# A change to a kernel

A Trainium2 kernel in raw Bass. Each change is traced through the code before it is run; then its result is given, and at the end why.

## The inputs

From the reference program:

~~~python
D_MODEL = 1024
BATCH = 1
SEQ = 256
DEPTH = 2
RET_HEADS = 8
RET_DK = 64
RET_DV = D_MODEL // RET_HEADS
RET_CHUNK = 128
RET_ROPE_BASE = 10000.0
ATT_HD = 64
ATT_HEADS = D_MODEL // ATT_HD
ATT_KV_HEADS = 4
WINDOW = 128
ATT_BLOCK = 128
ROPE_DIMS = ATT_HD // 4
ROPE_THETA = 500000.0
PEER_HEADS = 8
PEER_NKEYS = 128
PEER_EXPERTS = PEER_NKEYS * PEER_NKEYS
PEER_QDIM = 256
PEER_TOPK = 16
PEER_CHUNK = 128
EPS = 1e-6
NEG_INF = -1e30
kernel_name = "hybrid_retention_swa_peer_adaln"
_drawn_inputs = setup_inputs
def setup_inputs(seed: int = 0) -> dict:
    key = jax.random.key(seed)
    ks = jax.random.split(key, 18)
    D = D_MODEL
    in_w = 2 * RET_HEADS * RET_DK + 2 * RET_HEADS * RET_DV + ATT_HEADS * ATT_HD + 2 * ATT_KV_HEADS * ATT_HD + 2 * D
    nrm = jax.random.normal
    x = nrm(ks[0], (BATCH, SEQ, D), jnp.float32)
    c = nrm(ks[1], (BATCH, D), jnp.float32)
    positions = (jnp.arange(SEQ, dtype=jnp.int32)[None, :]
                 + jax.random.randint(ks[2], (BATCH, 1), 0, 1024, dtype=jnp.int32))
    ada_w = nrm(ks[3], (DEPTH, D, 6 * D), jnp.float32) * (0.2 * D ** -0.5)
    ada_b = nrm(ks[4], (DEPTH, 6 * D), jnp.float32) * 0.1
    norm1_g = 1.0 + 0.05 * nrm(ks[5], (DEPTH, D), jnp.float32)
    norm2_g = 1.0 + 0.05 * nrm(ks[6], (DEPTH, D), jnp.float32)
    w_in = nrm(ks[7], (DEPTH, D, in_w), jnp.float32) * D ** -0.5
    ret_gn_g = 1.0 + 0.05 * nrm(ks[8], (DEPTH, RET_HEADS * RET_DV), jnp.float32)
    sinks = 0.5 * nrm(ks[9], (DEPTH, ATT_HEADS), jnp.float32)
    w_out = nrm(ks[10], (DEPTH, D, D), jnp.float32) * D ** -0.5
    peer_wq = nrm(ks[11], (DEPTH, D, PEER_HEADS * PEER_QDIM), jnp.float32) * D ** -0.5
    peer_k1 = nrm(ks[12], (DEPTH, PEER_HEADS, PEER_NKEYS, PEER_QDIM // 2), jnp.float32) * (PEER_QDIM // 2) ** -0.5
    peer_k2 = nrm(ks[13], (DEPTH, PEER_HEADS, PEER_NKEYS, PEER_QDIM // 2), jnp.float32) * (PEER_QDIM // 2) ** -0.5
    peer_u = nrm(ks[14], (DEPTH, PEER_EXPERTS, D), jnp.float32) * D ** -0.5
    peer_v = nrm(ks[15], (DEPTH, PEER_EXPERTS, D), jnp.float32) * PEER_HEADS ** -0.5
    final_g = 1.0 + 0.05 * nrm(ks[16], (D,), jnp.float32)
    return {"x": x, "c": c, "positions": positions, "ada_w": ada_w, "ada_b": ada_b,
            "norm1_g": norm1_g, "norm2_g": norm2_g, "w_in": w_in, "ret_gn_g": ret_gn_g,
            "sinks": sinks, "w_out": w_out, "peer_wq": peer_wq, "peer_k1": peer_k1,
            "peer_k2": peer_k2, "peer_u": peer_u, "peer_v": peer_v, "final_g": final_g}
def setup_inputs(seed=0):
    import zlib
    import numpy as np
    out = dict(_drawn_inputs(seed))
    spreads = {}
    factors = {'norm1_g': 5.647, 'norm2_g': 5.557, 'ret_gn_g': 8.0, 'sinks': 32.762}
    for name, (base, spread) in spreads.items():
        noise = np.random.default_rng([zlib.crc32(name.encode()), seed]).standard_normal(out[name].shape)
        drawn = base * np.exp(spread * noise) if base else spread * noise
        out[name] = __import__('jax').numpy.asarray(drawn.astype(out[name].dtype))
    for name, factor in factors.items():
        out[name] = (out[name] * factor).astype(out[name].dtype)
    return out
~~~

## The kernel

This version passes the check below. Parts that the changes do not touch are left out, as marked.

~~~python
from contextlib import ExitStack
import concourse.bass as bass
import concourse.mybir as mybir
import numpy as np
F32 = mybir.dt.float32
F32R = mybir.dt.float32r
F16 = mybir.dt.float16
I32 = mybir.dt.int32
U32 = mybir.dt.uint32
U16 = mybir.dt.uint16
ALU = mybir.AluOpType
ACT = mybir.ActivationFunctionType
AX_X = mybir.AxisListType.X
ds = bass.ds
P = 128
D = 1024
SEQ = 256
DEPTH = 2
EPS = 1e-6
KC = D // P
TB = SEQ // P
RH, RDK, RDV = 8, 64, 128
# ... lines 23 to 25 left out
LOW_AT = 4
PH, NKEYS, TOPK = 8, 128, 16
# ... lines 28 to 31 left out
C_RQ, C_RK, C_RV, C_AQ, C_AK, C_AV, C_GB, C_GA, C_RG = 0, 4, 8, 16, 24, 26, 28, 36, 44
V_HALF = 512
N_WIN = 52
N_ROT = 9
GA_RAW = 41
N_WOUT, N_WQ, N_U, N_V = KC, 2 * PH, NKEYS, NKEYS
B_WIN = 0
B_WOUT = B_WIN + N_WIN
B_WQ = B_WOUT + N_WOUT
B_U = B_WQ + N_WQ
B_V = B_U + N_U
N_TOKEN = C_AQ - C_RV + C_GB - C_AV
# ... lines 44 to 49 stand in the diff
SH1, SC1, G1, SH2, SC2, G2 = range(0, N_MOD, KC)
MOD_FIRST = 2 * KC
MOD_GROUP = 4
MOD_WQ = tuple(B_WQ + m for m in (1, 2, 3, 4, 5, 6, 8, 10, 12, 14))
# ... lines 54 to 85 left out
W_PJ = 0
# ... lines 87 to 90 left out
W_SQ = W_HF + KC * SEQ
# ... lines 92 to 98 left out
W_VTOK = W_MASK + 2 * P
VW = D + AKV * AHD
W_S1 = W_VTOK + TB * VW
assert W_PT1 + AH * 2 * P == W_MASK and W_S1 + AH * 2 * P <= NKEYS * SEQ
W_QT = 0
# ... lines 104 to 118 left out
LATE_U = range(81, 123)
WIDE_U = tuple(FIRST_U) + tuple(LATE_U)
# ... lines 121 to 131 stand in the diff
def unit_at(i):
    pair, half, one = i // 4, i // 2 % 2, i % 2
# ... lines 134 to 154 left out
def ge(eng, sem, value):
    if isinstance(value, int) and value <= 0:
        return
    eng.wait_ge(sem, value)
class Steps:
    def __init__(self, eng, sem):
        self.eng, self.sem, self.n, self.shift = eng, sem, 0, 0
# ... lines 162 to 165 left out
    def wait(self, value=None):
# ... lines 167 to 177 left out
def build(nc, x, c, positions, consts, decay, mask, vectors, ada, win, wout, wq, keys, u, v, u_rows, out):
    ctx = ExitStack()
    with ctx:
        def sb(name, shape, dt=F32):
            return ctx.enter_context(nc.sbuf_tensor(name, shape, dt))
# ... lines 183 to 185 left out
        xT = sb("xT", [P, KC, SEQ])
        h_both = sb("h_both", [P, 2, KC, SEQ], F32R)
        h_hi, h_lo = h_both[:, 0], h_both[:, 1]
        raw = sb("raw", [P, RING, D])
        w_hi = sb("w_hi", [P, 2, D], F32R)
        w_lo = sb("w_lo", [P, 2, D], F32R)
# ... lines 192 to 200 left out
        mod = sb("mod", [P, DEPTH, N_MOD])
        alpha = sb("alpha", [P, KC])
# ... lines 203 to 205 left out
        moment = sb("moment", [P, 4, TB * RH])
        acted = sb("acted", [P, 2, SEQ])
        iota16 = sb("iota16", [P, NKEYS, 2], F16)
        row16 = sb("row16", [P, SEQ], F16)
        neg = sb("neg", [P, N_GATE, ACT_TOK])
# ... lines 211 to 216 stand in the diff
        ident_r = p_hi[:, 0, 0:P]
        eps = con[:, K_EPS:K_EPS + 1]
# ... lines 219 to 222 left out
        def words(at, *shape):
            n = int(np.prod(shape))
            ap = big[:, at:at + n]
            if len(shape) == 1:
                return ap
            names = " ".join("abcd"[:len(shape)])
            return ap.rearrange(f"p ({names}) -> p {names}", **dict(zip("abcd", shape)))
        pj = words(W_PJ, N_WIN, SEQ)
        sq = words(W_SQ, KC, SEQ)
# ... lines 232 to 243 left out
        qt = words(W_QT, 2 * PH, SEQ)
# ... lines 245 to 259 left out
        mod_ring_wq = words(W_MOD_WQ, 2, D)
# ... lines 261 to 263 left out
        rot_tmp = words(W_ROT, 2, 2, SEQ)
# ... lines 265 to 270 stand in the diff
        small_in, vec_in, c_in, pos_in = map(sem, ("small_in", "vec_in", "c_in", "pos_in"))
        x_in = [sem(f"x_in{a}") for a in range(2)]
        act_step, vec_step, unit_step = map(sem, ("act_step", "vec_step", "unit_step"))
        sig_c, cond_ready, angles, trig_made, trig_out, trig_in = map(sem, (
# ... lines 275 to 282 left out
        keys_in = sem("keys_in")
# ... lines 284 to 289 stand in the diff
        gn_shift = sem("gn_shift")
        gn_mean, gn_sq, gn_std, gn_normed, gn_turned, gn_scaled, gates_in = map(sem, (
            "gn_mean", "gn_sq", "gn_std", "gn_normed", "gn_turned", "gn_scaled", "gates_in"))
        att_taken, mix_done = map(sem, ("att_taken", "mix_done"))
        att_scored, att_max, att_exp, att_prob, att_turned, att_copied, att_out = map(sem, (
            "att_scored", "att_max", "att_exp", "att_prob", "att_turned", "att_copied", "att_out"))
        att_masked = sem("att_masked")
        merged, mhi_ready, mlo_ready = map(sem, ("merged", "mhi_ready", "mlo_ready"))
        score_ready, score_copied = map(sem, ("score_ready", "score_copied"))
        shifted, exped, gates_ready, choice_turned, choices_ready = map(sem, (
            "shifted", "exped", "gates_ready", "choice_turned", "choices_ready"))
        hot1_ready, hot2_pool, hot2_act, hot2_dve, gate_mat, gate_used = map(sem, (
            "hot1_ready", "hot2_pool", "hot2_act", "hot2_dve", "gate_mat", "gate_used"))
        ones_ready, score_used, producted = map(sem, ("ones_ready", "score_used", "producted"))
        phi_ready, plo_ready = map(sem, ("phi_ready", "plo_ready"))
        y_done, y_low, ulow_copied, sq_paired = map(sem, ("y_done", "y_low", "ulow_copied", "sq_paired"))
        ident_ready, picks_ready, picks_spread = map(sem, ("ident_ready", "picks_ready", "picks_spread"))
        tok_turned, tok_copied, row_used, sp_gelu, sp_weighed = map(sem, (
# ... lines 308 to 310 left out
        result, stored = map(sem, ("result", "stored"))
        EV = E_ALL
# ... lines 313 to 318 stand in the diff
        @block.sync
# ... lines 320 to 326 stand in the diff
                ge(sp, mod_used, n - 1 if n >= MOD_FIRST + 2 else 0)
                sp.dma_start((mod_ring_wq if late else mod_ring1)[:, n % 2, :], ada_all[n]).then_inc(mod_in1[n % 2], 16)
            def mod_load_v(n):
                sp.wait_ge(mod_used, n - 1)
                sp.dma_start(mod_ring2[:, n % 2, :], ada_all[n]).then_inc(mod_in2[n % 2], 16)
            def swap(l, g):
                c, half = (2 * g, RDK // 2) if g < 4 else (C_AQ + 2 * (g - 4), AHD // 8)
                ge(sp, rotated, N_ROT * l + g - 1)
                sp.wait_ge(out_taken, l * EV + evicted(c + 1) + 1)
                for at in (0, half, RDK, RDK + half):
                    to = at + half if at % RDK == 0 else at - half
                    sp.dma_start(rot_tmp[to:to + half, g % 2], pj[at:at + half, c:c + 2, :]).then_inc(swap_in[g % 2], 16)
            def mods_first(g, which):
                for a in range(2):
# ... lines 341 to 343 left out
                    sp.dma_start(mod_first[:, s, :], ada[0, n]).then_inc(scale_in[g] if by_pe else mod_in0[s], 16)
            def win_first(j):
                load(lambda l, m: win[l, m], j // RING, j % RING, 0, 0)
            sp.dma_start(cond[:], c.partition_broadcast(P)).then_inc(c_in, 16)
            sp.dma_start(con[:], consts).then_inc(small_in, 16)
# ... lines 349 to 371 left out
            for l in range(DEPTH):
                base = l * N_BLOCKS
                for q, (count, src) in enumerate(srcs):
# ... lines 375 to 424 left out
                    if q == 3:
# ... lines 426 to 432 left out
                        sp.wait_ge(picks_ready, l + 1)
# ... lines 434 to 444 left out
                    if q == 1:
                        sp.wait_ge(att_out, TB * (l + 1))
                        sp.dma_start(words(W_KT, 2 * PH * NKEYS), keys[l]).then_inc(keys_in, 16)
                    base += count
            for k in range(0, KC, 2):
                sp.wait_ge(result, k + 2)
                sp.dma_start(out[:, k:k + 2, :], hf[:, k:k + 2, :]).then_inc(stored, 16)
            sp.wait_ge(stored, 16 * (KC // 2))
        @block.gpsimd
# ... lines 454 to 460 stand in the diff
                    pair_squares(2 * l)
# ... lines 462 to 484 left out
            pair_squares(2 * DEPTH)
        @block.scalar
        def _(act):
# ... lines 488 to 495 stand in the diff
            act.wait_ge(c_in, 16)
# ... lines 497 to 502 left out
            def squares(q):
                if q == 0:
                    root_table()
                for k in range(KC):
                    if q == 0:
                        if k % 4 == 0:
                            act.wait_ge(x_in[k // 4], 16)
# ... lines 510 to 528 stand in the diff
                    if q == 0 and k % 2:
                        round_hi(k, k % RING)
# ... lines 531 to 536 left out
            def take_eight(n, dst):
                act.wait_ge(block_done, n + KC)
                for a in range(KC // 2):
                    nc.scalar.copy(dst[:, 2 * a:2 * a + 2, :], bank(4 + a).rearrange("p (a t) -> p a t", a=2)).then_inc(out_taken, 2)
            for l in range(DEPTH):
                norm(2 * l, SH1, l * N_BLOCKS)
                def copy_v(f):
                    act.wait_ge(block_done, l * N_BLOCKS + C_RV + 4 * (f + 1))
                    for t in range(TB):
                        nc.scalar.copy(vtok[:, t, V_HALF * f:V_HALF * (f + 1)], bank((M, E)[f][t])).then_inc(v_copied, 1)
                def copy_av():
                    act.wait_ge(block_done, l * N_BLOCKS + C_GB)
                    nc.scalar.copy(vtok[:, :, D:VW], bank(M[1]).rearrange("p (t n) -> p t n", t=TB)).then_inc(v_copied, 1)
# ... lines 550 to 563 left out
                def normed(g):
                    if g == 0:
                        act.wait_ge(gn_shift, l + 1)
                    for i in range(4 * g, 4 * g + 4):
                        last = nc.scalar.activation(ro_tok[:, i, :], ro_tok[:, i, :], ACT.Identity,
                                                    bias=moment[:, 0, i:i + 1], scale=moment[:, 3, i:i + 1])
                    last.then_inc(gn_normed, 1)
                def scaled(g):
                    act.wait_ge(gn_turned, 4 * l + g + 1)
                    for a in range(2):
                        col = V_GN + KC * l + 2 * g + a
                        last = nc.scalar.activation(
                            ro[:, 2 * g + a, :].rearrange("p (t n) -> p t n", t=TB),
                            bank(6 + g % 2).rearrange("p (t a n) -> p a t n", t=TB, a=2)[:, a], ACT.Copy,
                            scale=vec[:, col:col + 1])
                    last.then_inc(gn_scaled, 1)
                def exps(b, g):
# ... lines 581 to 585 left out
                    for h in range(4 * g, 4 * g + 4):
                        last = nc.scalar.activation(s_att[b][:, h, 0:w], s_att[b][:, h, 0:w], ACT.Exp,
                                                    bias=sm[:, 1, h:h + 1], accum_out=sm[:, 2, h:h + 1])
                    last.then_inc(att_exp, 1)
                def copy_p(b, g):
# ... lines 591 to 594 left out
                    else:
                        o = p_t[1][:, 2 * g:2 * g + 2, :, :]
                        i_ = bank(M[g % 2]).rearrange("p (h k n) -> p h k n", h=2, k=2)
                    nc.scalar.copy(o, i_).then_inc(att_copied, 1)
                def merged_hi(g):
                    act.wait_ge(merged, 4 * l + g + 1)
                    o = h_hi[:, 2 * g:2 * g + 2, :] if g else p_hi[:]
# ... lines 602 to 613 stand in the diff
                        nc.scalar.copy(pj[:, m:m + 1, :], bank(home(m))[:, SEQ:2 * SEQ]).then_inc(wide_copied, 1)
                    elif not (C_RV <= m < C_AQ or C_AV <= m < C_GB):
                        if wide(l, m - 1):
                            act.wait_ge(out_taken, l * EV + evicted(m))
                        take(n, pj[:, m:m + 1, :], func, m)
# ... lines 619 to 629 left out
                    if at == 13:
                        nc.scalar.activation(moment[:, 3, :], moment[:, 2, :], ACT.Sqrt, bias=eps,
                                             scale=1.0 / RDV).then_inc(gn_std, 1)
# ... lines 633 to 647 left out
                    if m in (41, 42):
                        gb = pj[:, C_GB + 4 * (m - 41):C_GB + 4 * (m - 40), :]
                        act.wait_ge(out_taken, l * EV + evicted(GA_RAW))
                        nc.scalar.activation(gb, gb, ACT.Sigmoid).then_inc(gates_in, 1)
                    if m == 43:
                        ga = pj[:, C_GA:GA_RAW, :]
                        nc.scalar.activation(ga, ga, ACT.Sigmoid).then_inc(gates_in, 1)
                    if m == 47:
                        merged_hi(0)
                act.wait_ge(block_done, l * N_BLOCKS + N_WIN)
# ... lines 658 to 664 stand in the diff
                        root_table()
                norm(2 * l + 1, SH2, l * N_BLOCKS + B_WQ)
                def copy_scores(pair):
                    for g in (2 * pair, 2 * pair + 1):
                        act.wait_ge(score_ready, 8 * l + g + 1)
                        unit = PH * (g % 2) + 2 * pair
                        nc.scalar.copy(score[:, unit:unit + 2, :],
# ... lines 672 to 679 stand in the diff
                    lo, hi = M_PROD + 4 * g, min(M_PROD + 4 * g + 4, N_U)
                    nc.scalar.copy(acts[:, lo:hi, :].rearrange("p m (h t) -> p (m h) t", h=2),
                                   ones[:, 0:DENSE // 2].unsqueeze(1).broadcast_to([P, 2 * (hi - lo), DENSE // 2])
                                   ).then_inc(ones_ready, 1)
                def hot(b):
                    if b >= 2:
                        act.wait_ge(gate_mat, N_GATE * l + b - 1)
                    for t in range(ACT_TOK):
                        o = hot2[:, b % 2, POOL_TOK + t, :]
                        col = b * BATCH + POOL_TOK + t
                        nc.scalar.activation(o, iota, ACT.Square, bias=rt[:, 1, col:col + 1], scale=-1.0).then_inc(act_step, 1)
                        st.n += 1
                    st.wait()
                    for t in range(ACT_TOK):
                        o = hot2[:, b % 2, POOL_TOK + t, :]
                        col = b * BATCH + POOL_TOK + t
                        last = nc.scalar.activation(o, o, ACT.Relu, bias=rt[:, 2, col:col + 1],
                                                    scale=neg[:, b, t:t + 1])
                    last.then_inc(hot2_act, 1)
                def round_pair(m, s):
                    nc.scalar.copy(pair_hi[s][:, 0:2, 0:nd], acts[:, ds(m, 2), 0:nd]).then_inc(phi_ready, 1)
# ... lines 701 to 703 left out
                for m in range(N_U):
# ... lines 705 to 729 left out
                    if m not in WIDE_U:
                        nc.scalar.activation(o, bank(E[m % 2])[:, 0:nd], ACT.Gelu).then_inc(out_taken, 1)
                    if m == 2:
                        copy_scores(3)
                    if m in (TOK_COPY_AT, TOK_COPY_AT + 1):
# ... lines 735 to 738 left out
                        nc.scalar.copy(h_own[TAIL, 512 * half:512 * (half + 1)], bank(M[half])[TAIL]).then_inc(tok_copied, 1)
# ... lines 740 to 744 left out
                def outputs(i, end=False):
                    for j in range(RING):
                        m = RING * i + j
                        n = l * N_BLOCKS + B_V + m
# ... lines 749 to 756 stand in the diff
                nc.scalar.activation(dots, dots, ACT.Gelu).then_inc(sp_gelu, 1)
                st.loop(N_V // RING - 1, 0, outputs, first=SP_ACT_AT // RING)
                root_table()
                outputs(N_V // RING - 1, end=True)
            squares(2 * DEPTH)
            root(2 * DEPTH)
        @block.vector
        def _(dve):
            st = Steps(dve, vec_step)
            us = Steps(dve, unit_step)
# ... lines 767 to 773 stand in the diff
                nc.vector.tensor_tensor_reduce(row, row, cond[:], 1.0, 0.0, ALU.mult, ALU.add,
                                               mod_sum[:, s:s + 1]).then_inc(mod_used, 1)
                if s:
                    dve.wait_ge(mod_used, n + 1)
                    st.link(tt(mod_all[:, n - 1:n + 1], mod_sum[:, 0:2], vec[:, V_ADAB + n - 1:V_ADAB + n + 1], ALU.add))
# ... lines 779 to 813 left out
            y0, ysq, rstd = rs[:, 0, :], rs[:, 1, :], rs[:, 2, :]
# ... lines 815 to 822 left out
            def scale(k):
                return stt(hf[:, k, :], xT[:, k, :], alpha[:, k:k + 1], rstd, ALU.mult, ALU.mult)
            def h_low(q, sh, k):
                dve.wait_ge(hhi_ready, KC * q + k + 1)
                stt(h_lo[:, k, :], hf[:, k, :], mod[:, q // 2, sh + k:sh + k + 1], h_hi[:, k, :].bitcast(F32),
                    ALU.add, ALU.subtract).then_inc(h_ready, 1)
            def first_mods(g):
# ... lines 830 to 840 left out
                st.done(tt(both(mod[:, 0, :], SH1), mod_sum[:, at:at + mine].rearrange("p (w k) -> p w k", k=2),
                           both(vec, V_ADAB + SH1), ALU.add))
                if by_pe:
                    n = SC1 + 2 * g
                    dve.wait_ge(scale_made, g - PE_GROUP + 1)
# ... lines 846 to 856 stand in the diff
                        first_mods(k // 2)
                        if k == 0:
                            rstd_chain(q)
                    scale(k).then_inc(scaled_x, 1)
                    if q == 0 and k % 2:
# ... lines 862 to 871 stand in the diff
                norm(2 * l, V_N1 + KC * l, SC1, SH1, l * N_BLOCKS)
                if l:
                    dve.wait_ge(trig_in, 16 * l)
                def rotate(g):
# ... lines 876 to 885 left out
                    tt(rot_tmp[:, g % 2], rot_tmp[:, g % 2], sinb, ALU.mult).then_inc(sin_done, 1)
                    dve.wait_ge(sin_done, N_ROT * l + g + 1)
                    st.wait()
                    tt(x2, x2, rot_tmp[:, g % 2], ALU.add).then_inc(rotated, 1)
# ... lines 890 to 935 left out
                def merge(g):
# ... lines 937 to 945 left out
                    tt(h2, h2, r2, ALU.add).then_inc(merged, 1)
                def merged_lo(g):
# ... lines 948 to 950 left out
                    tt(lo2, hf[:, h2, :], hi2.bitcast(F32), ALU.subtract).then_inc(mlo_ready, 1)
# ... lines 952 to 956 left out
                def add_wide(m):
                    at = [j for j in range(N_WIN) if wide(l, j)].index(m)
                    dve.wait_ge(wide_copied, at + 1)
                    tt(pj[:, m, :], pj[:, m, :], bank(home(m))[:, 0:SEQ], ALU.add).then_inc(out_taken, 1)
                for m in range(N_WIN):
# ... lines 962 to 968 stand in the diff
                    if m in ROTATE_AT[l]:
# ... lines 970 to 997 left out
                for k in range(N_WOUT - 1):
# ... lines 999 to 1003 left out
                    if k == 4:
# ... lines 1005 to 1010 stand in the diff
                    else:
# ... lines 1012 to 1018 stand in the diff
                val = stage_w[:, 1536:1568].rearrange("p (a k) -> p a k", a=2)
# ... lines 1020 to 1037 left out
                def unit(at, j):
# ... lines 1039 to 1068 left out
                    if j == 4:
# ... lines 1070 to 1075 left out
                        us.done(tt(pick, pick, idx.unsqueeze(2).broadcast_to([P, 2, TOPK, TOPK]), ALU.mult))
                        us.wait()
                        us.done(nc.vector.tensor_reduce(res[:, 0:2, i, :], pick, AX_X, ALU.add))
# ... lines 1079 to 1085 stand in the diff
                n0 = l * N_BLOCKS + B_U
                gt = res[:, 2, :, :]
                shift_w = s0.rearrange("p (a b) -> p a b", a=UNITS)
                def hot(b):
# ... lines 1090 to 1094 left out
                    tt(hot1h[:, b % 2], pairs.unsqueeze(2).broadcast_to([P, BATCH // 2, P, 2]),
                       iota16[:].unsqueeze(1).broadcast_to([P, BATCH // 2, P, 2]), ALU.is_equal).then_inc(hot1_ready, 1)
# ... lines 1097 to 1101 left out
                def weigh(b, products):
                    if b == 0:
                        dve.wait_ge(ones_ready, (l + 1) * ((N_PROD + 3) // 4))
                        dve.wait_ge(out_taken, l * EV + E_U + M_PROD)
# ... lines 1106 to 1224 left out
                for i in range(N_V // RING - 1):
                    outputs(i)
# ... lines 1227 to 1232 stand in the diff
                for k in range(KC):
                    if k < KC - 1:
                        dve.wait_ge(y_done, (KC - 1) * l + k + 1)
                    else:
# ... lines 1237 to 1244 stand in the diff
        @block.tensor
        def _(pe):
            mm, turn = nc.tensor.matmul, nc.tensor.transpose
            def project(n, e, j, both=False, nd=SEQ, behind=2, to=None, then=None):
                s = j % 2
                pe.wait_ge(hi_ready, n + 1)
# ... lines 1251 to 1262 left out
                pe.wait_ge(lo_ready, n + 1)
# ... lines 1264 to 1278 left out
            def project_eight():
                for k in range(KC):
# ... lines 1281 to 1285 left out
                    pe.wait_ge(hi_ready, k + 1)
                    pe.wait_ge(hhi_ready, k + 1)
                    for m in range(KC):
                        part(m, w_hi, h_hi)
                    pe.wait_ge(h_ready, k + 1)
                    for m in range(KC):
                        part(m, w_hi, h_lo)
                    pe.wait_ge(lo_ready, k + 1)
# ... lines 1294 to 1301 stand in the diff
                    return mm(o[s], w_hi[:, s, P * k:P * (k + 1)], h_lo[:, k, :], start=False, stop=(k == KC - 1))
                def low_with_hi(s, k):
                    mm(o[s], w_lo[:, s, P * k:P * (k + 1)], h_hi[:, k, :], start=False, stop=False)
                pe.wait_ge(hi_ready, n + 2)
                ge(pe, out_taken, e)
                pe.wait_ge(lo_ready, n + 1)
                for k in range(KC):
                    pe.wait_ge(hhi_ready, KC * q + k + 1)
                    for s in range(2):
                        with_hi(s, k)
                    low_with_hi(0, k)
                    if k:
                        pe.wait_ge(h_ready, KC * q + k)
                        for s in range(2):
                            with_lo(s, k - 1)
                pe.wait_ge(h_ready, KC * (q + 1))
                with_lo(0, KC - 1).then_inc(block_done, 1)
                pe.wait_ge(lo_ready, n + 2)
                for k in range(KC):
                    low_with_hi(1, k)
                with_lo(1, KC - 1).then_inc(block_done, 1)
# ... lines 1323 to 1325 left out
            def project_wide(l, m, j, after_wide=True, first=FIRST_U[0], halves=0):
                s, n = j % 2, l * N_BLOCKS + B_U + m
                pe.wait_ge(hi_ready, n + 1)
                pe.wait_ge(out_taken, l * EV + E_U + m - 2)
# ... lines 1330 to 1333 left out
                pe.wait_ge(lo_ready, n + 1)
# ... lines 1335 to 1340 left out
                last.then_inc(block_done, 1)
            def stage_wide(l):
                with pe.Fori(0, (N_U1 - TOK_AT) // LONG) as i:
# ... lines 1344 to 1350 stand in the diff
            def square_sums(q):
                for k in (0, 2, 6, 4, 7):
                    if k < 6:
                        pe.wait_ge(sq_paired, 3 * (q - 1) + k // 2 + 1)
                    square_sum(q, k)
            pe.wait_ge(small_in, 16)
            for k in range(KC):
                square_sum(0, k)
# ... lines 1359 to 1365 stand in the diff
                    n = l * N_BLOCKS + m
                    s, f, q = m % 2, (m - C_RV) // 4, (m - C_RV) % 4
                    o = [bank(b) for b in (M, E)[f]]
                    def part(t, c, w, h):
                        return mm(o[t], h[:, 2 * q + c, P * t:P * (t + 1)], w[:, s, V_HALF * c:V_HALF * (c + 1)],
                                  start=(q == 0 and c == 0 and w is w_hi and h is h_hi),
                                  stop=(q == 3 and c == 1 and w is w_lo))
                    pe.wait_ge(hi_ready, n + 1)
                    for t in range(TB):
                        if l and q == 0:
                            pe.wait_ge(out_taken, l * EV + (C_RV - 1 if f else 1) + t)
# ... lines 1377 to 1379 left out
                    pe.wait_ge(lo_ready, n + 1)
# ... lines 1381 to 1383 left out
                    last.then_inc(block_done, 1)
# ... lines 1385 to 1465 left out
                def att_sum(b):
# ... lines 1467 to 1471 left out
                    for h in range(AH):
                        kv = h // (AH // AKV)
                        o = ps[AHD * (h % 2):AHD * (h % 2 + 1), (4 if b else 6) + h // 8, P * (h // 2 % 4):P * (h // 2 % 4 + 1)]
                        for kb in range(b + 1):
# ... lines 1476 to 1482 stand in the diff
                        project_av(m)
                    else:
                        if C_AQ <= m < C_AQ + 4:
                            pe.wait_ge(v_copied, V_COPIES * l + m - C_AQ + 1)
# ... lines 1487 to 1504 left out
                for k in range(N_WOUT):
# ... lines 1506 to 1516 left out
                    if close:
                        pe.wait_ge(lo_ready, n + 1)
# ... lines 1519 to 1524 left out
                    else:
# ... lines 1526 to 1528 left out
                        pe.wait_ge(lo_ready, n + 1)
                        for m in range(KC):
# ... lines 1531 to 1538 stand in the diff
                    pe.wait_ge(out_taken, l * EV + E_WQ + 4 * pair + 4)
                    for g in (2 * pair, 2 * pair + 1):
                        if g >= 2:
                            pe.wait_ge(score_copied, 8 * l + g - 1)
                        for a in range(4):
                            h, side, t = 2 * pair + a // 2, a % 2, g % 2
# ... lines 1545 to 1551 stand in the diff
                for m in range(2):
                    project(l * N_BLOCKS + B_U + m, l * EV + E_U + m, m % RING, nd=DENSE)
# ... lines 1554 to 1618 left out
                def outputs_y(i, blocks, first=False, last_ones=False):
                    for j in range(blocks):
# ... lines 1621 to 1639 left out
                        else:
# ... lines 1641 to 1644 left out
                            pe.wait_ge(lo_ready, n + 1)
                            for c in range(KC):
                                last = part_y(j, c, 2)
                        last.then_inc(block_done, 1)
# ... lines 1649 to 1661 left out
                pe.wait_ge(hi_ready, n + 1)
                pe.wait_ge(lo_ready, n + 1)
                q = 2 * l + 2
                for c in range(KC):
# ... lines 1666 to 1672 stand in the diff
    con[:, K_ONE:K_ONE + P] = 1
    con[:, K_IOTA:K_IOTA + P] = np.arange(P)
# ... lines 1675 to 1750 left out
~~~

## The check

Each version is built for the chip and then run in the instruction-level simulator with its race detector on. The run must end, and the outputs must be finite and agree with the reference within bounds. A version can fail by a data race, a semaphore race, a deadlock, NaN or inf, wrong values, a read of memory that it has not written, or a refusal by the build. The simulator fills memory that was never written with NaN and refuses most reads of bytes that still belong to an earlier tile. The race detector takes semaphore waits and drains, with what follows from them, as order. Queue order serves between TensorE's matmuls and transposes, except in the row-tile case below; on another engine it does not order a compute instruction's write after an earlier compute instruction's read, whatever the distance. It also counts as data races, when nothing orders them, two engines on one PSUM bank and 32-partition quadrant, reads included; two matmuls from different row tiles of one tiling mode into one bank and quadrant; and two Pool instructions in which different Q7 cores both read or both write the same 16 partitions, the cores being counted from each operand's start partition. A wait on an engine's compute instruction covers its earlier compute instructions. Most reads of SBUF or PSUM bytes last written under another tensor's name are refused, padding included.

## Change 1, to the kernel above

~~~diff
--- before.py
+++ after.py
@@ -44,6 +44,11 @@
 E_WIN = N_WIN - N_TOKEN
 E_WQ, E_U, E_ALL = E_WIN, E_WIN + N_WQ, E_WIN + N_WQ + N_U
 N_BLOCKS = B_V + N_V
+LIFTED = {base + s for base in (B_WQ, N_BLOCKS, N_BLOCKS + B_WQ) for s in range(2)}
+LIFT_ORDER = ((0, 0), (1, 1), (None, 2), (None, 3), (2, None), (3, None), (4, None), (5, None), (6, None), (7, None))
+LW = SEQ + 1
+SUMS_AT = 2
+PAIR_AT = 5
 RING = 4
 LONG = 16
 N_MOD = 6 * KC
@@ -121,11 +126,13 @@
 assert G_FIRST < LATE_U[0] and N_U1 % 4 == 3 and LATE_U[0] % 4 == 1 and (LATE_U[-1] + 1) % 4 == 3
 EU = (1, 6, 7, 0)
 def wide(l, m):
-    return l > 0 and (2 <= m < C_RV or C_AQ <= m < C_AV or C_GB <= m < GA_RAW)
+    return l > 0 and (4 <= m < C_RV or C_AQ <= m < C_AV or C_GB <= m < GA_RAW)
 def evicted(m):
     if m >= B_WQ:
         return E_WQ + m - B_WQ
     return m - (C_AQ - C_RV) * (m >= C_AQ) - (C_GB - C_AV) * (m >= C_GB)
+def covered(n):
+    return 3 if isinstance(n, int) and n - 1 in LIFTED else 1
 def score_heads(j):
     h = 8 * (j // 4) + 4 * (j % 2) + 2 * (j // 2 % 2)
     return h, h + 1
@@ -211,6 +218,7 @@
         cond_t = sb("cond_t", [P, KC])
         spare = sb("spare", [P, 2 * SP_PICKS + 3 * SP_STEPS])
         number16 = sb("number16", [P, TOPK], F16)
+        lift_shift = sb("lift_shift", [P, 2])
         ps = ctx.enter_context(nc.psum_tensor("ps", [P, 8, 512], F32))
         trig_dram = nc.dram_tensor("trig_scratch", [P, 4 * SEQ], F32, kind="Internal").ap()
         ident, ones, iota = (con[:, a:a + P] for a in (K_ID, K_ONE, K_IOTA))
@@ -265,6 +273,7 @@
         rs = words(W_VTOK, 3, SEQ)
         tw = [words(at, 4, SEQ) for at in (W_VTOK + 4 * SEQ, W_HF)]
         sig = words(W_S1, D)
+        lifted = words(W_S1, KC, LW)
         turned_at = words(W_S1 + D, 2, SEQ)
         raw_in = [sem(f"raw_in{s}") for s in range(RING)]
         hi_ready, lo_ready, block_done, out_taken = map(sem, ("hi_ready", "lo_ready", "block_done", "out_taken"))
@@ -284,6 +293,7 @@
         x_ready, sq_ready, ssq_ready, root_ready, scaled_x, hhi_ready, h_ready = map(sem, (
             "x_ready", "sq_ready", "ssq_ready", "root_ready", "scaled_x", "hhi_ready", "h_ready"))
         wide_copied = sem("wide_copied")
+        shift_ready, lift_ready, pair_scaled, sq_own = map(sem, ("shift_ready", "lift_ready", "pair_scaled", "sq_own"))
         swap_in = [sem(f"swap_in{s}") for s in range(2)]
         sin_done, rotated, v_copied = map(sem, ("sin_done", "rotated", "v_copied"))
         ret_scored, ret_decayed, ret_out, ret_copied = map(sem, ("ret_scored", "ret_decayed", "ret_out", "ret_copied"))
@@ -313,6 +323,11 @@
         bank = lambda b: ps[:, b, :]
         E, M, Y = (0, 1), (2, 3), (4, 5, 6, 7)
         YC = (1, 0, 2, 3, 4, 5, 6, 7)
+        def sq_wait(eng, q, k):
+            if 0 < q < 2 * DEPTH and k >= 4:
+                eng.wait_ge(sq_own, 4 * (q - 1) + k - 3)
+            else:
+                eng.wait_ge(sq_ready, (KC + 4 * (q - 1) if q else 0) + k + 1)
         def home(m):
             return (M if m < 2 or C_AQ <= m < C_AQ + 2 else E)[m % 2]
         block = ctx.enter_context(nc.Block())
@@ -320,7 +335,10 @@
         def _(sp):
             def load(src, i, j, base, l):
                 n = base + RING * i + j
-                ge(sp, lo_ready, n - RING + 1)
+                if isinstance(n, int) and n - RING in LIFTED:
+                    sp.wait_ge(block_done, n - RING + 1)
+                else:
+                    ge(sp, lo_ready, n - RING + 1)
                 sp.dma_start(raw[:, j, :], src(l, RING * i + j)).then_inc(raw_in[j], 16)
             ada_all = ada.rearrange("l n p d -> (l n) p d")
             def mod_load(n, late=False):
@@ -454,7 +472,7 @@
         def _(pool):
             def pair_squares(q):
                 for k in (0, 2, 4):
-                    pool.wait_ge(sq_ready, KC * q + k + 2)
+                    sq_wait(pool, q, k + 1)
                     nc.gpsimd.tensor_tensor(sq[:, k, :], sq[:, k, :], sq[:, k + 1, :], ALU.add).then_inc(sq_paired, 1)
             for l in range(DEPTH):
                 if l:
@@ -488,8 +506,8 @@
             st = Steps(act, act_step)
             def round_hi(n, j):
                 act.wait_ge(raw_in[j], (n - j) * (16 // RING) + 16)
-                ge(act, block_done, n - 1)
-                nc.scalar.copy(w_hi[:, j % 2, :], raw[:, j, :]).then_inc(hi_ready, 1)
+                ge(act, block_done, n - 3 if isinstance(n, int) and n - 2 in LIFTED else n - 1)
+                nc.scalar.copy(w_hi[:, j % 2, :], raw[:, j, :]).then_inc(hi_ready, covered(n))
             def take(n, dst, func, m):
                 act.wait_ge(block_done, n + 1)
                 nc.scalar.activation(dst, bank(home(m))[:, 0:SEQ], func).then_inc(out_taken, 1)
@@ -510,19 +528,39 @@
                     else:
                         act.wait_ge(x_ready, KC * (q - 1) + k + 1)
                     nc.scalar.activation(sq[:, k, :], xT[:, k, :], ACT.Square).then_inc(sq_ready, 1)
+            def lift(q, k):
+                act.wait_ge(x_ready, KC * (q - 1) + k + 1)
+                nc.scalar.activation(lifted[:, k, 0:SEQ], xT[:, k, :], ACT.Copy, scale=alpha[:, k:k + 1]).then_inc(lift_ready, 1)
+            def square_x(q, k):
+                act.wait_ge(x_ready, KC * (q - 1) + k + 1)
+                nc.scalar.activation(sq[:, k, :], xT[:, k, :], ACT.Square).then_inc(sq_ready, 1)
+            def take_pair(q, dst):
+                act.wait_ge(pair_scaled, q)
+                for s in range(2):
+                    nc.scalar.activation(dst[:, s, :], dst[:, s, :], ACT.Identity, bias=lift_shift[:, s:s + 1]
+                                         ).then_inc(out_taken, 1)
             def root(q):
                 act.wait_ge(ssq_ready, q + 1)
                 nc.scalar.activation(rs[:, 0, :], bank(E[1])[:, 0:SEQ], ACT.Abs_reciprocal_sqrt, bias=eps,
                                      scale=1.0 / D).then_inc(root_ready, 1)
             def norm(q, sh, n):
                 l = q // 2
-                squares(q)
                 if q:
-                    round_hi(n + 1, (n + 1) % RING)
+                    for a, b in LIFT_ORDER:
+                        if a is not None:
+                            lift(q, a)
+                        if b is not None:
+                            square_x(q, b)
+                        if a == 3:
+                            round_hi(n + 3, (n + 3) % RING)
+                else:
+                    squares(q)
                 root(q)
                 for k in range(KC):
                     if q == 0 and k % 2 == 0:
                         round_hi(k, k % RING)
+                    if q and k == PAIR_AT + 1:
+                        take_pair(q, qt if q % 2 else pj)
                     act.wait_ge(scaled_x, KC * q + k + 1)
                     nc.scalar.activation(h_hi[:, k, :], hf[:, k, :], ACT.Identity, bias=mod[:, l, sh + k:sh + k + 1]
                                          ).then_inc(hhi_ready, 1)
@@ -602,12 +640,12 @@
                     nc.scalar.copy(o, hf[:, 2 * g:2 * g + 2, :]).then_inc(mhi_ready, 1)
                 for m in range(N_WIN):
                     n = l * N_BLOCKS + m
-                    if l or m >= KC - 2:
+                    if m >= (2 if l else KC - 2):
                         round_hi(n + 2, (m + 2) % RING)
                     func = ACT.Copy if m < GA_RAW else ACT.Sigmoid if m < C_RG else ACT.Silu
                     if l == 0 and m == KC - 1:
                         take_eight(0, pj[:, 0:KC, :])
-                    if l == 0 and m < KC:
+                    if m < (2 if l else KC):
                         continue
                     if wide(l, m):
                         act.wait_ge(block_done, n + 1)
@@ -658,7 +696,10 @@
                 for g in (1, 2):
                     merged_hi(g)
                 for k in range(N_WOUT - 1):
-                    round_hi(l * N_BLOCKS + B_WOUT + k + 2, (k + 2) % RING)
+                    if k < N_WOUT - 2:
+                        round_hi(l * N_BLOCKS + B_WOUT + k + 2, (k + 2) % RING)
+                    else:
+                        round_hi(l * N_BLOCKS + B_WQ + 2, 2)
                     if k == 2:
                         merged_hi(3)
                     if k == 1:
@@ -672,8 +713,9 @@
                                        bank(M[g % 2]).rearrange("p (a n) -> p a n", a=2)).then_inc(score_copied, 1)
                 for m in range(N_WQ):
                     n = l * N_BLOCKS + B_WQ + m
-                    round_hi(n + 2, (m + 2) % RING)
-                    take(n, qt[:, m:m + 1, :], ACT.Copy, m)
+                    if m >= 2:
+                        round_hi(n + 2, (m + 2) % RING)
+                        take(n, qt[:, m:m + 1, :], ACT.Copy, m)
                     if m in (6, 10, 14):
                         copy_scores((m - 6) // 4)
                 def fill(g):
@@ -749,8 +791,10 @@
                         if j % 2 == 0 and not (end and j):
                             act.wait_ge(block_done, n)
                             round_pair(m + 2, 1 - j // 2)
-                        if not (end and (j == 3 or j == 2 and l == DEPTH - 1)):
+                        if not (end and j >= 2):
                             round_hi(n + 2, (j + 2) % RING)
+                        if end and j == 2 and l < DEPTH - 1:
+                            round_hi(n + 4, 2)
                 act.wait_ge(producted, (l + 1) * N_PROD)
                 st.loop(SP_ACT_AT // RING, 0, outputs)
                 act.wait_ge(row_used, 2 * SP_STEPS * l + SP_STEPS)
@@ -767,7 +811,7 @@
             tt, ts, stt = nc.vector.tensor_tensor, nc.vector.tensor_scalar, nc.vector.scalar_tensor_tensor
             def low(n, j):
                 dve.wait_ge(hi_ready, n + 1)
-                tt(w_lo[:, j % 2, :], raw[:, j, :], w_hi[:, j % 2, :].bitcast(F32), ALU.subtract).then_inc(lo_ready, 1)
+                tt(w_lo[:, j % 2, :], raw[:, j, :], w_hi[:, j % 2, :].bitcast(F32), ALU.subtract).then_inc(lo_ready, covered(n))
             mod_all = mod[:].rearrange("p l n -> p (l n)")
             def mod_block(n, row):
                 s = n % 2
@@ -846,11 +890,21 @@
                     st.done(tt(mod[:, 0, n:n + 2], bank(2 + g - PE_GROUP)[:, 0:2], vec[:, V_ADAB + n:V_ADAB + n + 2], ALU.add))
                 st.wait()
                 gains(0, V_N1, SC1, 2 * g, 2 * g + 2)
+            def shifts(q):
+                sh = SH2 if q % 2 else SH1
+                nc.vector.tensor_copy(lifted[:, :, SEQ], mod[:, q // 2, sh:sh + KC]).then_inc(shift_ready, 1)
+            def scale_pair(q, n):
+                dve.wait_ge(block_done, n + 2)
+                dst = qt if q % 2 else pj
+                tt(dst[:, 0:2, :], ps[:, M[0]:M[1] + 1, 0:SEQ], rstd.unsqueeze(1).broadcast_to([P, 2, SEQ]), ALU.mult)
+                nc.vector.tensor_copy(lift_shift[:], ps[:, M[0]:M[1] + 1, SEQ]).then_inc(pair_scaled, 1)
             def norm(q, gain, sc, sh, n):
                 l = q // 2
-                if q % 2:
-                    low(n + 1, (n + 1) % RING)
                 if q:
+                    for k in range(4, KC):
+                        tt(sq[:, k, :], xT[:, k, :], xT[:, k, :], ALU.mult).then_inc(sq_own, 1)
+                    for a in (2, 3):
+                        low(n + a, (n + a) % RING)
                     rstd_chain(q)
                 for k in range(KC):
                     if q == 0 and k % 2 == 0:
@@ -862,10 +916,10 @@
                         for a in (k - 1, k):
                             h_low(q, sh, a)
                             low(a, a % RING)
+                    if q and k == PAIR_AT:
+                        scale_pair(q, n)
                     if q and k:
                         h_low(q, sh, k - 1)
-                    if k == LOW_AT and q and q % 2 == 0:
-                        low(n + 1, (n + 1) % RING)
                 if q:
                     h_low(q, sh, KC - 1)
             for l in range(DEPTH):
@@ -962,7 +1016,7 @@
                     n = l * N_BLOCKS + m
                     if m and wide(l, m - 1):
                         add_wide(m - 1)
-                    if m >= (1 if l else KC - 1):
+                    if m >= (3 if l else KC - 1):
                         low(n + 1, (m + 1) % RING)
                     if l == 0 and m in (ANGLE_AT, ANGLE_AT + 1):
                         angle(1, m - ANGLE_AT)
@@ -1005,6 +1059,7 @@
                         merged_lo(3)
                     mod_at(B_WOUT + k)
                 gains(l, V_N2 + KC * l, SC2, 0, KC)
+                shifts(2 * l + 1)
                 for k in range(KC):
                     if k < KC - 2:
                         dve.wait_ge(mix_done, 3 * l + k // 2 + 1)
@@ -1012,7 +1067,6 @@
                         dve.wait_ge(block_done, l * N_BLOCKS + B_WQ)
                     stt(xT[:, k, :], bank(4 + k // 2)[:, SEQ * (k % 2):SEQ * (k % 2 + 1)],
                         mod[:, l, G1 + k:G1 + k + 1], xT[:, k, :], ALU.mult, ALU.add).then_inc(x_ready, 1)
-                low(l * N_BLOCKS + B_WQ, B_WQ % RING)
                 norm(2 * l + 1, V_N2 + KC * l, SC2, SH2, l * N_BLOCKS + B_WQ)
                 s0, s1, cand, cand1 = (stage_w[:, 2 * P * a:2 * P * (a + 1)] for a in range(4))
                 pick = stage_w[:, 1024:1280].bitcast(F16).rearrange("p (a b c) -> p a b c", a=2, b=TOPK)
@@ -1079,7 +1133,8 @@
                 nd = DENSE
                 nc.vector.tensor_copy(ident_r, ident).then_inc(ident_ready, 1)
                 for m in range(1, N_WQ):
-                    low(l * N_BLOCKS + B_WQ + m + 1, (B_WQ + m + 1) % RING)
+                    if m >= 3:
+                        low(l * N_BLOCKS + B_WQ + m + 1, (B_WQ + m + 1) % RING)
                     mod_at(B_WQ + m)
                     if m >= Q_FIRST:
                         unit((m - Q_FIRST) // UNIT_BLOCKS, (m - Q_FIRST) % UNIT_BLOCKS)
@@ -1227,6 +1282,7 @@
                 outputs(N_V // RING - 1, end=True)
                 if l + 1 < DEPTH:
                     gains(l + 1, V_N1 + KC * (l + 1), SC1, 0, KC)
+                    shifts(2 * l + 2)
                 else:
                     st.link(ts(alpha[:], vec[:, V_FIN:V_FIN + KC], RSTD_FACTOR, None, ALU.mult))
                 dve.wait_ge(y_low, KC * (l + 1))
@@ -1237,8 +1293,6 @@
                         dve.wait_ge(block_done, (l + 1) * N_BLOCKS)
                     to = xT[:, k, 0:nd]
                     stt(to, bank(YC[k])[:, 0:nd], mod[:, l, G2 + k:G2 + k + 1], to, ALU.mult, ALU.add).then_inc(x_ready, 1)
-                if l + 1 < DEPTH:
-                    low((l + 1) * N_BLOCKS, 0)
             rstd_chain(2 * DEPTH)
             for k in range(KC):
                 scale(k).then_inc(result, 1)
@@ -1294,8 +1348,23 @@
                     for m in range(KC):
                         last = part(m, w_lo, h_hi)
                     last.then_inc(block_done, 1)
+            def lifted_pair(q, n):
+                for s in range(2):
+                    pe.wait_ge(raw_in[s], n * (16 // RING) + 16)
+                pe.wait_ge(shift_ready, q)
+                if q % 2 == 0:
+                    pe.wait_ge(x_ready, KC * (q - 1) + M[1] + 1)
+                for k in range(KC):
+                    pe.wait_ge(lift_ready, KC * (q - 1) + k + 1)
+                    for s in range(2):
+                        last = mm(bank(M[s])[:, 0:LW], raw[:, s, P * k:P * (k + 1)], lifted[:, k, :], start=(k == 0),
+                                  stop=(k == KC - 1))
+                        if k == KC - 1:
+                            last.then_inc(block_done, 1)
+                    if k == SUMS_AT:
+                        square_sums(q)
             def project_pair(q, n, e):
-                o = [bank(home(s))[:, 0:SEQ] for s in range(2)]
+                o = [bank(E[s])[:, 0:SEQ] for s in range(2)]
                 def with_hi(s, k):
                     mm(o[s], w_hi[:, s, P * k:P * (k + 1)], h_hi[:, k, :], start=(k == 0), stop=False)
                 def with_lo(s, k):
@@ -1344,7 +1413,7 @@
                     for j in range(LONG):
                         project_wide(l, TOK_AT + LONG * i + j, TOK_AT + j)
             def square_sum(q, k):
-                pe.wait_ge(sq_ready, KC * q + k + 1)
+                sq_wait(pe, q, k)
                 last = mm(bank(E[1])[:, 0:SEQ], ones, sq[:, k, :], start=(k == 0), stop=(k == KC - 1))
                 if k == KC - 1:
                     last.then_inc(ssq_ready, 1)
@@ -1359,7 +1428,8 @@
             first_scales(PE_GROUP)
             for l in range(DEPTH):
                 if l:
-                    project_pair(2 * l, l * N_BLOCKS, l * EV)
+                    lifted_pair(2 * l, l * N_BLOCKS)
+                    project_pair(2 * l, l * N_BLOCKS + 2, l * EV)
                 else:
                     project_eight()
                 def project_v(m):
@@ -1476,7 +1546,7 @@
                             last = mm(o, vtok[:, kb, D + AHD * kv:D + AHD * (kv + 1)], p_t[b][:, h, kb, :],
                                       start=(kb == 0), stop=(kb == b))
                     last.then_inc(att_out, 1)
-                for m in range(2 if l else KC, N_WIN):
+                for m in range(4 if l else KC, N_WIN):
                     if C_RV <= m < C_AQ:
                         project_v(m)
                     elif C_AV <= m < C_GB:
@@ -1531,8 +1601,8 @@
                             last = part(m, 2)
                     last.then_inc(block_done, 1)
                 pe.wait_ge(out_taken, l * EV + E_WIN)
-                square_sums(2 * l + 1)
-                project_pair(2 * l + 1, l * N_BLOCKS + B_WQ, l * EV + E_WQ)
+                lifted_pair(2 * l + 1, l * N_BLOCKS + B_WQ)
+                project_pair(2 * l + 1, l * N_BLOCKS + B_WQ + 2, l * EV + E_WQ)
                 def scores(pair):
                     if pair == 0:
                         pe.wait_ge(keys_in, 16 * (l + 1))
@@ -1545,7 +1615,7 @@
                             last = mm(bank(M[g % 2])[:, P * a:P * (a + 1)], qt[:, 2 * h + side, P * t:P * (t + 1)],
                                       kt[:, 2 * h + side, :], start=True, stop=True)
                         last.then_inc(score_ready, 1)
-                for m in range(2, N_WQ):
+                for m in range(4, N_WQ):
                     project(l * N_BLOCKS + B_WQ + m, l * EV + E_WQ + m if m >= 4 else None, m % RING)
                     if m in (5, 9, 13):
                         scores((m - 5) // 4)
@@ -1666,7 +1736,8 @@
                     for which in range(3):
                         last = part_y(RING - 1, c, which)
                     last.then_inc(block_done if c == KC - 1 else y_done, 1)
-                square_sums(q)
+                if l + 1 == DEPTH:
+                    square_sums(q)
 def constants():
     con = np.zeros((P, K_ALL), np.float32)
     con[:, K_ID:K_ID + P] = np.eye(P)
~~~

### Trace

**Step 1. The hunks.**
- `LIFTED` names blocks 60, 61, 332, 333, 392, 393 (B_WQ=60, N_BLOCKS=332); it adds `LIFT_ORDER`, LW=257, `SUMS_AT`, `PAIR_AT`.
- `wide` starts at m=4; `covered(n)` gives +3 after a lifted pair.
- New SBUF `lift_shift` [P,2]; `lifted` is 8×257 words of `big` at W_S1.
- New semaphores `shift_ready`, `lift_ready`, `pair_scaled`, `sq_own`; helper `sq_wait`.
- SP `load`: a slot that held a lifted block waits on `block_done`.
- Pool: `pair_squares` uses `sq_wait`.
- ACT: `round_hi` changed; `lift`, `square_x`, `take_pair` added; rounding indices move in w_in, w_out, wq and the end of V.
- DVE: `shifts`, `scale_pair`, squares 4..7 into `sq`; `low` calls move.
- PE: `lifted_pair` on banks 2,3; `project_pair` on banks 0,1 for blocks n+2, n+3; `square_sums` moves inside.

**Step 2. Do the hi/lo counts still match?** For q=1, n=60. The w_out loop rounds up to block 59 at k=5, and k=6 rounds 62. Since 61 is in LIFTED, `hi_ready` goes 60→63; `norm` rounds 63, giving 64. `low(62)` waits 63 and moves `lo_ready` 60→63; `low(63)` waits 64. The wq loop resumes with `round_hi` of 64 at m=2 and `low` of 64 at m=3. At the end of V, j=2 (m=126) rounds 330+4=334, with 333 lifted: 332→335. The arithmetic holds at both transitions.

**Step 3. Are w_hi and w_lo overwritten too early?** Rounding 62 waits for `block_done` 59, so block 58, the last user of slot 0, is finished. Rounding 63 has 61 in LIFTED and waits 60, so block 59 is finished. `low` inherits this through `hi_ready`. Closed.

**Step 4. Raw slots.** `lifted_pair` waits `raw_in[s]` ≥ 60·4+16=256, the sixteenth load of slot s, which is block 60+s. Block 64's load waits `block_done` ≥ 61, if its `n` is a Python int. Were `n` a loop register, only `lo_ready` would guard it. The load loops are left out (375 to 424), so no finding rests on that.

**Step 5. Does PE hang in square_sums at k=2?** PE has by then needed lifts 0 to 2 only. It then waits for ACT squares 0..3, Pool pairs, and `sq_own`. ACT runs `LIFT_ORDER` without needing the lifted blocks; its one PE wait is `block_done` ≥ n for block n+3, already earned by the preceding projection. DVE posts `sq_own` before its `low` waits. For q=1, k=6: `sq_own` ≥ 3; k=7: ≥ 4. `sq_ready` totals 8+4·3=20 before q=4, and `sq_wait` asks 8+12+k+1 there. No cycle.

**Step 6. PSUM banks.** At q even, `x_ready` ≥ 8(q-1)+4 frees banks 1,0,2,3 (YC order). At q odd w_out sums lie in banks 4..7, and `out_taken` is awaited. The sums use bank 1; `root` reads it on ACT. `project_pair` writes bank 1 only after `hhi_ready` 8q+1, which follows `root` on ACT and, through `scaled_x`, the DVE chain. Banks 2,3 are read by `scale_pair` after `block_done` n+2; later users wait `out_taken`, raised by `take_pair` after `pair_scaled`. 257 fp32 columns are 1028 bytes, within one bank. `scale_pair` has one PSUM tensor input, which VectorE may take. No conflict.

**Step 7. Pair arithmetic and order.** Columns 0..255 hold W·(alpha·x), multiplied by `rstd`; column 256 holds W·shift, added as bias. That equals W·h. `shifts` writes column 256 before `shift_ready`; `lift` writes the rest before `lift_ready`. ACT meets `take_pair` at k=6, DVE `scale_pair` at k=5, and PE's lifted blocks need no `hhi_ready`. `take_pair` waits on the later copy, which also covers the product. These close. What else lies at W_KT and W_MOD_WQ is left out.

**Step 8. Squares on DVE.** Formerly ACT squared all of xT, waiting `x_ready` for each k. Now `norm` opens on DVE with

`for k in range(4, KC): tt(sq[:, k, :], xT[:, k, :], xT[:, k, :], ALU.mult).then_inc(sq_own, 1)`.

The producer is DVE as well: `stt(xT[:, k, :], ...).then_inc(x_ready, 1)`. For q=1 the queue reads: stt 0..5 after `mix_done`, stt 6 and 7 after `block_done` 60, then tt on xT 4, 5, 6, 7. The removed line `low(l * N_BLOCKS + B_WQ, B_WQ % RING)` stood between the two. Question: does any wait cover the stt writes before the tt reads?

The only DVE waits here are `mix_done` and `block_done`, raised by PE. PE's w_out blocks do not depend on the stt of xT; the dependence runs the other way. No `st.wait`, and no `dve.wait_ge(x_ready, ...)`, precedes the loop. At q=2 the residual loop ends with stt 7, `low` is removed there too, and the next instructions are `norm(2)`'s squares; the waits were `y_done`, `y_low` and `block_done`, again not descended from `x_ready` of k=4..7.

**Step 9. Could queue order serve?** The Trainium skill's page on VectorE perf modes says the drain between ops does not make a same-engine read after a write safe, though one intervening op removed the staleness it measured. Here three ops stand between the write and read of each k. So silicon values would likely be right, but the check takes semaphore waits and drains as order, and queue order as serving between TensorE's matmuls and transposes, except in the row-tile case. The surrounding code keeps to that: `rotate` waits `sin_done` on DVE's own product, `mod_block` waits `mod_used` on its own reduction, and ACT's `hot` calls `st.wait()` between its two loops. The new reads have no such wait.

**Step 10. Other reuse of sq by DVE.** The sq[4..7] bytes lie in `big`, and earlier readers of that region fed PE before the `block_done` that DVE awaited. That side closes on the printed lines.

**Step 11. Weighing.** Counts, banks and the deadlock question come out clean. The open point is DVE reading xT[:, 4..7] just written by DVE with nothing ordering write and read, first met at q=1 on every schedule. The residual doubt is whether the detector lets a distant same-queue read after a write stand. The expectation is a data race report on `xT` between the residual update and the new squares.

Verdict before the run: it fails with a data race (chance of passing: 35 in 100).

### Result

The version failed with a data race.

~~~text
RaceCondition: Single-core race (core 0)
READ(xT) without proper synchronization with prior op WRITE(xT) which is DVE instruction #395, but this READ is only synchronized with DVE instructions through #389.
Prior Instruction I-6662 : DVE TensorScalarPtr wait:S[mix_done]>=3 out=[dt.float32@xT_set+1024:[[2048, 128], [1, 256]]] in=[dt.float32@ps_set+3072:[[4096, 128], [1, 256]], dt.float32@mod_set+20:[[96, 128], [1, 1]], dt.float32@xT_set+1024:[[2048, 128], [1, 256]]] op0=AluOpType.mult reverse0=False op1=AluOpType.add reverse1=False apply_transpose=False is_tensor_scalar_addr=False is_scalar_tensor_tensor=True is_tensor_tensor_scan=False negate_second_output=False  update:S[x_ready]++1
Current Instruction I-6669 : DVE TensorTensor out=[dt.float32@big_set+19456:[[32768, 128], [1, 256]]] in=[dt.float32@xT_set+1024:[[2048, 128], [1, 256]], dt.float32@xT_set+1024:[[2048, 128], [1, 256]]] op=AluOpType.mult  update:S[sq_own]++1
~~~

## Trying a fix

Step 8 found it. Instruction #395 is the residual `stt` writing xT[:, 4] with `x_ready`; I-6669 squares it for `sq_own`, ordered only through #389. Each square at q=1, 2 and 3 needs its own `x_ready` count, `KC * (q - 1) + k + 1`, as ACT's `square_x` has.

~~~diff
--- before.py
+++ after.py
@@ -903,4 +903,5 @@
                 if q:
                     for k in range(4, KC):
+                        dve.wait_ge(x_ready, KC * (q - 1) + k + 1)
                         tt(sq[:, k, :], xT[:, k, :], xT[:, k, :], ALU.mult).then_inc(sq_own, 1)
                     for a in (2, 3):
~~~

Each new wait names the residual update of the same k. For q=1 the counts are 5 to 8, for q=2 13 to 16, for q=3 21 to 24, all posted by DVE before `norm`, so no deadlock arises. The danger is a second fault hidden behind the first: reuse of `big` at W_S1, or load 336 if its index is a loop register and only `lo_ready` guards the lifted raw slot. Passing is more likely than not. Chance of passing: 70 in 100.

The patched version passed the check.

The run confirms that the waits order the new squares after the residual updates and close no cycle; on a chip the patched version was not run. It cures the fault and keeps the squares on DVE. "Each square … needs its own `x_ready` count" is too strong: one wait for `KC * q` before the loop would serve. The worries over `big` at W_S1 and over load 336 rest on left-out lines, and no run tested either alone.

## Why change 1 failed

The check takes semaphore waits and drains as order, and by the message DVE's queue order does not put a read after DVE's own earlier write. In the passing kernel ACT made these squares after `act.wait_ge(x_ready, KC * (q - 1) + k + 1)`; change 1 moved the squares to DVE without that wait.

On a chip (not run) harm is unlikely. The VectorE page says the drain does not make a same-engine read after a write safe, but measured that one intervening DVE op removes the staleness. Three stand between here for every k. The same page notes that AWS's compiler still wants a semaphore, so the wait is sound practice.

The trace in hindsight. The verdict before the run was right. Step 8 decided it by finding no wait descended from `x_ready`, and step 9 applied the check's rule; both hold. Recounting confirms `hi_ready` 60→63→64 and 332→335, the raw wait of 256, `sq_own` 3 and 4, and the 20 earlier `sq_ready` increments. Step 4 left the guard on block 64's load open, because the load loops are left out. Step 10 closed "on the printed lines" without naming the earlier users of that part of `big`; the offsets are left out, so it was a guess. The patched version adds only the waits and passes, which settles in the simulator the points of steps 4, 5, 6 and 10: load guards, deadlock, bank conflicts and reuse of `sq`.

To carry over. When work moves to the engine that produces its input, check that a semaphore wait or a drain still puts the read after the write, as the old engine's wait on that producer did: on DVE, queue order and waits on PE work that does not itself depend on the write do not order a read after DVE's own write for this check.
